# A change to a kernel

A Trainium2 kernel in Tile for eight cores. Each change is traced through the code before it is run; then its result is given, and at the end why.

## The inputs

From the reference program:

~~~python
D_MODEL = 1024
BATCH = 1
SEQ = 512
DEPTH = 2
N_GROUPS = 4
GROUP_WIDTH = D_MODEL // N_GROUPS
D_MIX = N_GROUPS * GROUP_WIDTH
HEAD_DIM = 64
N_HEADS_G = GROUP_WIDTH // HEAD_DIM
RWKV_LORA = 32
RWKV_DECAY_SCALE = math.exp(-0.5)
RWKV_LNX_EPS = 64e-5
RWKV_IN = 3 * GROUP_WIDTH + 2 * RWKV_LORA
RWKV_COLS = RWKV_IN + GROUP_WIDTH
BRANCH_COLS = 4 * GROUP_WIDTH
W_IN_COLS = RWKV_COLS + 3 * BRANCH_COLS
CONV_WIDTH = 3
MOBA_BLOCK = 256
MOBA_TOPK = 3
MOBA_QBLOCK = 128
RET_CHUNK = 128
REL_BUCKETS = 32
REL_MAX_DIST = 128
NORM_EPS = 1e-6
kernel_name = "hymba_style_rwkv7_conv_moba_retnet_hybrid"
_drawn_inputs = setup_float32
def setup_float32(seed: int = 0) -> dict:
    key = jax.random.key(0)
    ks = jax.random.split(key, 17)
    f32 = jnp.float32
    nrm = lambda k, shape: jax.random.normal(k, shape, f32)
    G, L = GROUP_WIDTH, RWKV_LORA
    return {
        "x": nrm(ks[0], (BATCH, SEQ, D_MODEL)),
        "norm_w": 1.0 + 0.02 * nrm(ks[1], (DEPTH, D_MODEL)),
        "w_in": nrm(ks[2], (DEPTH, D_MODEL, W_IN_COLS)) * D_MODEL ** -0.5,
        "w_out": nrm(ks[3], (DEPTH, D_MIX, D_MODEL)) * D_MIX ** -0.5,
        "rwkv_mu": jax.random.uniform(ks[4], (DEPTH, RWKV_IN), f32),
        "rwkv_w0": 0.5 * nrm(ks[5], (DEPTH, G)),
        "rwkv_w2": nrm(ks[6], (DEPTH, L, G)) * 0.5 * L ** -0.5,
        "rwkv_a0": 0.5 * nrm(ks[7], (DEPTH, G)),
        "rwkv_a2": nrm(ks[8], (DEPTH, L, G)) * 0.5 * L ** -0.5,
        "rwkv_k_k": 0.85 + 0.05 * nrm(ks[9], (DEPTH, G)),
        "rwkv_k_a": 1.0 + 0.05 * nrm(ks[10], (DEPTH, G)),
        "rwkv_r_k": 0.1 * nrm(ks[11], (DEPTH, N_HEADS_G, HEAD_DIM)),
        "rwkv_lnx_w": 1.0 + 0.02 * nrm(ks[12], (DEPTH, G)),
        "rwkv_lnx_b": 0.02 * nrm(ks[13], (DEPTH, G)),
        "conv_w": nrm(ks[14], (DEPTH, CONV_WIDTH, G)) * CONV_WIDTH ** -0.5,
        "rel_bias": 0.5 * nrm(ks[15], (REL_BUCKETS, N_HEADS_G)),
        "final_norm_w": 1.0 + 0.02 * nrm(ks[16], (D_MODEL,)),
    }
def setup_float32(seed=0):
    import zlib
    import numpy as np
    out = dict(_drawn_inputs(seed))
    spreads = {}
    factors = {'rwkv_k_k': 8.0,
     'rwkv_lnx_w': 6.953,
     'rwkv_lnx_b': 6.882,
     'final_norm_w': 8.165,
     'rel_bias': 3.522}
    for name, (base, spread) in spreads.items():
        noise = np.random.default_rng([zlib.crc32(name.encode()), seed]).standard_normal(out[name].shape)
        drawn = base * np.exp(spread * noise) if base else spread * noise
        out[name] = __import__('jax').numpy.asarray(drawn.astype(out[name].dtype))
    for name, factor in factors.items():
        out[name] = (out[name] * factor).astype(out[name].dtype)
    return out
def setup_inputs():
    return {k: jnp.asarray(v).astype(jnp.bfloat16) for k, v in setup_float32(0).items()}
~~~

## The kernel

This version passes the check below. Parts that the changes do not touch are left out, as marked.

~~~python
import math
import ml_dtypes
import numpy as np
import concourse.bass as bass
from concourse import mybir
bf = mybir.dt.bfloat16
f32 = mybir.dt.float32
ACT = mybir.ActivationFunctionType
OP = mybir.AluOpType
GROUPS = [list(range(8))]
T, D, L = 512, 1024, 2
C = 64
DECAY = math.exp(-0.5)
NEG = -1.0e30
NP_ = 14
(MU_R, MU_K, MU_V, MU_L, W0, A0, K_K, K_A, R_K, LNW, LNB, CW0, CW1, CW2) = range(NP_)
def input_shard_spec():
    hd = ("core_b", "hbm")
    return {
        "x": (None, ("core_a", "core_b", "hbm"), None),
        "rwkv_w0": (None, hd),
        "rwkv_w2": (None, None, hd),
# ... lines 23 to 32 left out
def _bucket(d):
    d = np.asarray(d)
    df = np.maximum(d, 1).astype(np.float32)
    large = 16 + (np.log(df / np.float32(16)) / np.float32(math.log(8.0)) * np.float32(16)).astype(np.int32)
    large = np.minimum(large, 31)
    return np.where(d < 16, d, large)
def _pack(parts, rows=128):
    offs, arrs, o = {}, [], 0
    for k, v in parts.items():
        offs[k] = (o, v.shape[1])
        arrs.append(v)
        o += v.shape[1]
    return offs, np.concatenate(arrs, 1).astype(ml_dtypes.bfloat16)
def _consts():
    eye = np.eye(128, dtype=np.float32)
    blk = np.zeros((128, 128), np.float32)
# ... lines 49 to 53 left out
    rw = {
# ... lines 55 to 58 left out
        "scanm": np.tile((np.arange(256) % 64 != 0).astype(np.float32), (128, 1)),
# ... lines 60 to 64 left out
    th = (1.0 / (10000.0 ** np.linspace(0.0, 1.0, 32, dtype=np.float32))).astype(np.float32)
# ... lines 66 to 68 left out
    at = {
        "flip": eye[::-1].copy(),
        "swp": swp,
        "cos": np.concatenate([np.ones((64, T)), cs], 0),
        "sin": np.concatenate([np.zeros((64, T)), sn], 0),
    }
# ... lines 75 to 82 left out
def _decay_tables():
    out = np.zeros((4, 128, T), np.float32)
    s = np.arange(128)[:, None]
    t = np.arange(T)[None, :]
    for h in range(4):
        lg = math.log(1.0 - 2.0 ** (-5.0 - h))
        out[h] = np.where(t >= s, np.exp(lg * np.maximum(t - s, 0)), 0.0)
    return out.reshape(512, T).astype(ml_dtypes.bfloat16)
def kernel(tc, ins, outs):
    nc = tc.nc
    V, S, G, PE = nc.vector, nc.scalar, nc.gpsimd, nc.tensor
    pid = nc.partition_id()
    (co, carr), (ro, rarr), (ao, aarr), oarr = _consts()
    NT = max(rarr.shape[1], aarr.shape[1])
# ... lines 97 to 110 left out
    SYNC = mybir.DependencyInfo(mybir.DependencyClass.Sync, mybir.DependencyReason.DATA)
    with contextlib.ExitStack() as es:
        pool = es.enter_context(tc.sbuf_pool(name="glob", bufs=1))
        dpool = es.enter_context(tc.tile_pool(name="dr", bufs=1, space=bass.MemoryType.DRAM))
        def sb(shape, dt, name):
            return pool.tile(shape, dt, name=name)
# ... lines 117 to 127 left out
        nws = [sb([128, 512], bf, f"nw{l}") for l in range(3)]
        def load_nw(l, eng):
            src = ins["norm_w"][l] if l < 2 else ins["final_norm_w"]
            src = src[0:D]
            src = bass.AP(tensor=src.tensor, offset=src.offset, ap=[[512, 2], [0, 64], [1, 512]])
            return [eng.dma_start(out=nws[l][:], in_=src)]
# ... lines 134 to 136 left out
        K = {k: cst[:, o:o + n] for k, (o, n) in co.items()}
# ... lines 138 to 140 left out
        held = []
        def load_w(l, slots, eng, hold=False):
            wv = ins["w_in"][l].rearrange("(k p) c -> p k c", p=128)
            for q in slots:
                rwo = (0, None, 256, 1088, 512, 1344, 832, 1600, 1856)[q]
                ato = (2112, 3136, 2368, 3392, 2624, 3648, 2880, 3904, 2112)[q]
                if q == 1:
                    base = isat * (ato - 768) + isat * h64 + 768
                else:
                    base = h64 + isat * (ato - rwo) + rwo
                i = eng.dma_start(out=wts[l][:, :, q, :], in_=wv[:, :, bass.ds(base, 64)])
                if hold:
                    held.append(i)
        def load_wo(l):
            wov = ins["w_out"][l].rearrange("(a e c p) n -> e a p c n", a=2, e=2, c=4, p=64)
            for e in range(2):
                for a in range(2):
                    held.append(nc.sync.dma_start(out=wos[l][64 * e:64 * e + 64, 4 * a:4 * a + 4, :], in_=wov[e, a]))
# ... lines 159 to 173 left out
        def late_params():
            for p, v in ((LNW, "rwkv_lnx_w"), (LNB, "rwkv_lnx_b")):
                held.append(nc.gpsimd.dma_start(out=prow[:, p, :], in_=ins[v][:, :]))
            held.append(nc.gpsimd.dma_start(out=prow[:, R_K, :], in_=ins["rwkv_r_k"][:, 0, :]))
            held.append(nc.gpsimd.dma_start(out=prow[:, CW0:CW0 + 3, :], in_=ins["conv_w"][:, :, :]))
            held.append(V.tensor_copy(lw[64:128, :, :], lw[0:64, :, :]))
        dect = sb([128, 512], bf, "dect")
        bv = sb([1, 640], bf, "bv")
        bdram = dpool.tile([1, 640], bf, name="bdram")
# ... lines 183 to 185 left out
        hwa = sb([128, 2, 2], f32, "hwa")
        hka = sb([128, 2, 2], f32, "hka")
        cdg = [sb([128, 3, 128], bf, f"cdg{l}") for l in range(L)]
        rblk = [sb([128, 128], bf, f"rblk{l}") for l in range(L)]
        psb0 = tc.psum_pool(name="psb0", bufs=1)
        psb = psb0.__enter__()
        NOSYNC = mybir.DependencyInfo(mybir.DependencyClass.NoSync, mybir.DependencyReason.DATA)
        def prm_cols(psum, lo, hi):
            pps = psum([128, hi - lo, 2], bf)
            for i in range(lo, hi):
                for th in range(2):
                    PE.transpose(pps[64 * th:64 * th + 64, i - lo, :], prow[:, i, :], K["eye"][0:2, 0:2])
            V.tensor_copy(prm[:, lo:hi, :], pps[:])
        def params(psum):
            prm_cols(psum, 0, A0 + 1)
            V.tensor_scalar(omu[:], prm[:, 0:4, :], -1.0, 1.0, OP.mult, OP.add)
            V.tensor_scalar(hwa[:], prm[:, W0:A0 + 1, :], 0.5, None, OP.mult)
        def params2(psum):
            prm_cols(psum, A0 + 1, NP_)
            V.tensor_scalar(hka[:, 0, :], prm[:, K_A, :], 0.5, None, OP.mult)
            V.tensor_scalar(hka[:, 1, :], prm[:, K_A, :], -0.5, 1.0, OP.mult, OP.add)
        def warm(psum, n, rhs=None, after=None):
            if rhs is None:
                rhs = last_pl[0][:].rearrange("p b t -> p (b t)")
            wps_ = psum([128, math.prod(rhs.shape[1:])])
            for i in range(n):
                for d in range(2):
                    m = PE.matmul(wps_[64 * d:64 * d + 64, :], lhsT=K["eye"][:, 64 * d:64 * d + 64], rhs=rhs, start=True, stop=True)
                    if after is not None and i + d == 0:
                        tc.add_manual_dep(m.ins, after.ins.name, NOSYNC, reason="filler behind this")
        last_pl = [None]
        def bias_table(psum):
            for i, (a, b) in enumerate(((0, 512), (512, 640))):
                bps = psum([1, 512])
                PE.matmul(bps[:, 0:b - a], lhsT=rb[:], rhs=oneh[:, a:b], start=True, stop=True)
                S.copy(bv[:, a:b], bps[:, 0:b - a])
            nc.gpsimd.dma_start(out=bdram[:], in_=bv[:])
            bsrc = bdram[0:1, 0:512]
            bsrc = bass.AP(tensor=bsrc.tensor, offset=bsrc.offset, ap=[[1, 128], [1, 512]])
            return nc.gpsimd.dma_start(out=btab[:], in_=bsrc)
        hTs = [[sb([128, 8, 4, 64], bf, f"hT{l}{d}") for d in range(2)] for l in range(L)]
# ... lines 227 to 232 left out
        mhalf = sb([128, 4], f32, "mhalf")
        V.memset(mhalf[:], -0.5)
        QRI = sb([128, 4, 3, 64], bf, "QRI")
        ysq = sb([128, 4, 65], f32, "ysq")
        HPZ = sb([128, 4, 2, 64], f32, "HPZ")
        halo = sb([128, 4], f32, "halo")
        Pt = sb([128, 4, 65], f32, "Pt")
        rsb = sb([128, 512], f32, "rsb")
        qsc = sb([128, 2], f32, "qsc")
        def init_consts():
            V.memset(ysq[:, :, 64:65], 64e-5)
            V.memset(Pt[:, :, 0:1], 1.0)
            V.memset(halo[0:64, :], 0.0)
            V.memset(rsb[0:64, :], 1.0)
            V.memset(qsc[0:64, 0:1], 0.125)
            V.memset(qsc[64:128, 0:1], 1.0)
            V.memset(qsc[0:64, 1:2], 1.0)
            V.memset(qsc[64:128, 1:2], 0.125)
        def rstd(xh, name, psb, split=False):
            ss = [pool.tile([128, 1], f32, name=f"ss{name}{h}") for h in range(2)]
            nps = psb.tile([128, 1], f32, name="nps", tag="p0")
            for h in range(2):
                junk = pool.tile([128, 256], bf, name=f"junk{h}", tag=f"junk{h}")
# ... lines 256 to 260 left out
            warm(lambda sh: psb.tile(sh, f32, name='wm', tag='p2'), 5, K["eye"].unsqueeze(1).broadcast_to([128, 2, 128]), m)
            rst = pool.tile([128, 1], f32, name=f"rst{name}")
            ms = pool.tile([128, 1], f32, name=f"ms{name}")
# ... lines 264 to 266 left out
        def boundary(xh, nw, name, psb, cc, sems, hT, split=False):
            xnw = [pool.tile([128, 256], bf, name=f"xnw{h}", tag=f"xnw{h}") for h in range(2)]
            if not split:
                V.tensor_tensor(xnw[0][:], xh[0], nw[:, 0:256], OP.mult)
            rst, mi, pw = rstd(xh, name, psb, split)
            if split:
                V.tensor_tensor(xnw[0][:], xh[0], nw[:, 0:256], OP.mult)
            x1 = V.tensor_tensor(xnw[1][:], xh[1], nw[:, 256:512], OP.mult)
            if not split:
                tc.add_manual_dep(x1.ins, mi.ins.name, NOSYNC, reason="the mean square goes first")
            rdg = pool.tile([128, 128], bf, name="rdg", tag="rdg")
            V.tensor_scalar(rdg[:], K["eye"], rst[:], None, OP.mult)
            tps = psb.tile([128, 4, 2, 64], f32, name="tps", tag="p1b")
            for b in range(4):
                m2 = PE.matmul(tps[:, b].rearrange("p d t -> p (d t)"), lhsT=xnw[b // 2][:, 128 * (b % 2):128 * (b % 2) + 128], rhs=rdg[:], start=True, stop=True)
            pls = []
            for d in range(2):
                pl = pool.tile([128, 4, 64], bf, name=f"pl{d}{name}")
                c = (S.copy if d == 0 else V.tensor_copy)(pl[:], tps[:, :, d, :])
                pls.append((pl, c))
            for d in range(2):
                cc.remote_dma_broadcast_einops(
                    hT[d][:].rearrange("p r k t -> p r (k t)"), pls[d][0][:].rearrange("p b t -> p (b t)"),
                    remote_sem=sems[d], repeat="R p f -> S p R f")
            for d in range(2):
                cc.wait_inc(sems[d], 16, acquire=[hT[d][:]])
            last_pl[0] = pls[0][0]
            if not split:
                warm(lambda sh: psb.tile(sh, f32, name="wm", tag="p2"), 8, xs[:, 0:256], m2)
            return pls[1][1], pls[0][1], m2, pw
        def rwkv(l, open_exchange):
            hT = hTs[l]
            wt = wts[l]
            def hx(k, th):
                return hT[k // 4][:, 4 * th:4 * th + 4, k % 4, :]
            def P(i):
                return prm[:, i, l:l + 1]
            with contextlib.ExitStack() as e2:
                wp = e2.enter_context(tc.sbuf_pool(name=f"rw{l}", bufs=1))
                pp = e2.enter_context(tc.psum_pool(name=f"rp{l}", bufs=1))
                def w(name, shape=(128, 256), dt=bf):
                    return wp.tile(list(shape), dt, name=f"{name}_{l}")
                cnt = [0, 0]
                def ps(shape, dt=f32):
                    cnt[0] += 1
                    return pp.tile(shape, dt, name=f"ps{cnt[0]}_{l}", tag=f"b{cnt[0] % ring[0]}")
                ring = [6]
                def side(shape, dt=f32):
                    cnt[1] += 1
                    return pp.tile(shape, dt, name=f"sd{cnt[1]}_{l}", tag=f"s{cnt[1] % 2}")
                TH = (slice(0, 64), slice(64, 128))
                def proj(wfn, half, p):
                    for k in range(4 * half, 4 * half + 4):
                        for th in range(2):
                            PE.matmul(p[TH[th]], lhsT=wfn(k), rhs=hx(k, th), start=k == 0, stop=k == 7)
                def side_half(q, half, p):
                    proj(lambda k: wt[:, k, q, :], half, p)
                def mix(p, mi, out):
                    t1 = wp.tile([128, 256], f32, name=f"mx{mi}_{l}")
                    S.activation(t1[:], p[:], ACT.Copy, scale=omu[:, mi, l:l + 1])
                    V.tensor_copy(halo[64:128, mi:mi + 1], p[0:64, 255:256])
                    V.scalar_tensor_tensor(out[:, 1:256], p[:, 0:255], P(mi), t1[:, 1:256], OP.mult, OP.add)
                    V.scalar_tensor_tensor(out[:, 0:1], halo[:, mi:mi + 1], P(mi), t1[:, 0:1], OP.mult, OP.add)
                def v3(t):
                    return t[:].rearrange("p (c t) -> p c t", c=4)
                def dmm(out, lh, rh, start=True, stop=True, cs_=range(4)):
                    for c in cs_:
                        for th in range(2):
                            PE.matmul(out(TH[th], c), lhsT=lh(TH[th], c), rhs=rh(TH[th], c), start=start, stop=stop)
                mask4 = K["mask"].rearrange("p (a t) -> p a t", a=2).unsqueeze(1).broadcast_to([128, 4, 2, 64])
                maskl4 = K["maskl"].unsqueeze(1).broadcast_to([128, 4, 64])
                eye4 = K["eye64"].unsqueeze(1).broadcast_to([128, 4, 64])
                ey = K["eye"]
                if l == 0:
                    G.tensor_copy(QRI[:, :, 2, :], eye4)
                    G.memset(HPZ[:], 0.0)
                warm(ps, 13 if l == 0 else 6)
                man = tc.manual_schedule(engines={mybir.EngineType.PE, mybir.EngineType.Activation, mybir.EngineType.DVE, mybir.EngineType.Pool})
                man.__enter__()
                wfs = [lambda k: wt[:, k, 1, :], lambda k: wt[:, k, 2, :], lambda k: wt[:, k, 0, :], lambda k: wt[:, k, 4, :]]
                lo, pk, pr, pv = [ps([128, 256]) for _ in range(4)]
                for f, p in zip(wfs, (lo, pk, pr, pv)):
                    proj(f, 0, p)
                for f, p in zip(wfs, (lo, pk, pr, pv)):
                    proj(f, 1, p)
                if l == 0:
                    params(ps)
                    warm(ps, 4)
                lm, km, rm, vm = w("lm"), w("km"), w("rm"), w("vm")
                mix(lo, MU_L, lm)
                mix(pk, MU_K, km)
                lt = w("lt")
                i = S.activation(lt[:], lm[:], ACT.Tanh)
                if l == 0:
                    late_loads(i)
                if l == 0:
                    params2(side)
                wps = ps([128, 256])
                aps = ps([128, 256])
                for th in range(2):
                    PE.matmul(wps[TH[th], :], lhsT=lw[64 * th:64 * th + 32, l, :], rhs=lt[64 * th:64 * th + 32, :], start=True, stop=True,
                              tile_position=(64 * th, 64 * th))
                for th in range(2):
                    PE.matmul(aps[TH[th], :], lhsT=lw[64 * th + 32:64 * th + 64, l, :], rhs=lm[64 * th + 32:64 * th + 64, :], start=True, stop=True,
                              tile_position=(64 * th + 32, 64 * th))
                mix(pr, MU_R, rm)
                sq = w("sq")
                S.activation(sq[:], km[:], ACT.Square, scale=P(K_K))
                pbc = side([128, 2, 256])
                pgh = side([128, 2, 256])
                pb, pc, pg, ph = pbc[:, 0], pbc[:, 1], pgh[:, 0], pgh[:, 1]
                side_half(3, 0, pb)
                nps = ps([128, 4])
                for c in range(4):
                    for th in range(2):
                        PE.matmul(nps[TH[th], c:c + 1], lhsT=sq[TH[th], 64 * c:64 * c + 64], rhs=K["blk"][TH[th], 64 * th:64 * th + 1], start=True, stop=True)
                ssb = w("ssb", (128, 4), f32)
                V.tensor_scalar(ssb[:], nps[:], 1e-24, None, OP.max)
                rin = w("rin", (128, 4))
                G.tensor_tensor(rin[:], ssb[:], mhalf[:], OP.pow)
                tw = w("tw", dt=f32)
                S.activation(tw[:], wps[:], ACT.Tanh, bias=hwa[:, 0, l:l + 1], scale=0.5)
                side_half(3, 1, pb)
                side_half(5, 0, pc)
                side_half(5, 1, pc)
                sg = w("sg", dt=f32)
                V.tensor_scalar(sg[:], tw[:], 1.0, None, OP.add)
                cs = w("cs", dt=f32)
                V.tensor_tensor_scan(cs[:], K["scanm"], sg[:], 0.0, OP.mult, OP.add)
                cs3 = cs[:].rearrange("p (c t) -> p c t", c=4)
                ta = w("ta")
                S.activation(ta[:], aps[:], ACT.Tanh, bias=hwa[:, 1, l:l + 1], scale=0.5)
                ff = w("ff")
                S.activation(ff[:], ta[:], ACT.Identity, bias=hka[:, 1, l:l + 1], scale=hka[:, 0, l:l + 1])
                pinv = w("pinv", (128, 4, 64), f32)
                S.activation(pinv[:], cs3, ACT.Exp, scale=0.5 * DECAY)
                S.activation(Pt[:, :, 1:65], cs3, ACT.Exp, scale=-0.5 * DECAY)
                kp = w("kp")
                G.tensor_tensor(kp[:], km[:], ff[:], OP.mult)
                Kt = w("Kt", (128, 4, 64))
                G.tensor_tensor(Kt[:], v3(kp), pinv[:], OP.mult)
                G.tensor_tensor(QRI[:, :, 1, :], v3(rm), Pt[:, :, 1:65], OP.mult)
                v1, v2 = w("v1", dt=f32), w("v2", (128, 257), f32)
                G.memset(v2[0:64, 0:1], 0.0)
                S.activation(v2[:, 1:257], pv[:], ACT.Copy, scale=P(MU_V))
                S.activation(v1[:], pv[:], ACT.Copy, scale=omu[:, MU_V, l:l + 1])
                G.tensor_copy(v2[64:128, 0:1], v2[0:64, 256:257])
                G.tensor_tensor(vm[:], v1[:], v2[:, 0:256], OP.add)
                ab = w("ab")
                V.scalar_tensor_tensor(v3(ab), v3(ta), 1.0, pinv[:], OP.add, OP.mult)
                rinv = ps([128, 256])
                for c in range(4):
                    for th in range(2):
                        PE.matmul(rinv[TH[th], 64 * c:64 * c + 64], lhsT=rin[TH[th], c:c + 1].broadcast_to([64, 64]), rhs=ey[TH[th], 64 * th:64 * th + 64], start=True, stop=True)
                kkn = w("kkn")
                V.scalar_tensor_tensor(kkn[:], km[:], P(K_K), rinv[:], OP.mult, OP.mult)
                nB = w("nB", (128, 4, 64))
                V.scalar_tensor_tensor(nB[:], v3(ab), -0.5, v3(kkn), OP.mult, OP.mult)
                V.tensor_tensor(QRI[:, :, 0, :], v3(kkn), Pt[:, :, 0:64], OP.mult)
                pbs, tcg, pcs, c3 = w("pbs"), w("tcg"), w("pcs"), w("c3")
                tg, pgc = w("tg"), w("pgc")
                cc_ = w("cc", (128, 258))
                cu = w("cu", (128, 258))
                side_half(6, 0, pg)
                side_half(6, 1, pg)
                side_half(7, 0, ph)
                S.copy(pbs[:], pb)
                S.copy(cc_[:, 2:258], pc)
                S.activation(tg[:], pg, ACT.Tanh, scale=0.5)
                n1p = ps([128, 4, 64])
                dmm(lambda s, c: n1p[s, c], lambda s, c: QRI[s, c, 0, :], lambda s, c: nB[s, c])
                N1 = w("N1", (128, 4, 64))
                V.tensor_tensor(N1[:], n1p[:], maskl4, OP.mult)
                MK = w("MK", (128, 4, 2, 64))
                kps = ps([128, 4, 2, 64])
                dmm(lambda s, c: kps[s, c], lambda s, c: Kt[s, c], lambda s, c: QRI[s, c, 0:2, :])
                V.tensor_tensor(MK[:], kps[:], mask4, OP.mult)
                tq = ps([128, 4, 64], bf)
                for c in range(4):
                    for th in range(2):
                        PE.transpose(tq[TH[th], c, :], QRI[TH[th], c, 0, :], ey[TH[th], 64 * th:64 * th + 64])
                X0 = w("X0", (128, 4, 2, 64))
                S.copy(X0[:, :, 0, :], tq[:])
                ntp = ps([128, 4, 64], bf)
                for c in range(4):
                    for th in range(2):
                        PE.transpose(ntp[TH[th], c, :], N1[TH[th], c, :], ey[TH[th], 64 * th:64 * th + 64])
                NT = w("NT", (128, 4, 64))
                S.copy(NT[:], ntp[:])
                Vt = w("Vt", (128, 4, 64))
                tv = ps([128, 4, 64])
                vm3 = v3(vm)
                for c in range(4):
                    for th in range(2):
                        PE.matmul(tv[TH[th], c, :], lhsT=vm3[TH[th], c, :], rhs=K["vcen"][TH[th], :], start=True, stop=True)
                S.copy(Vt[:], tv[:])
                Ktok = w("Ktok", (128, 4, 64))
                MB = w("MB", (128, 4, 2, 64))
                def tok_major(dst, src):
                    t_ = ps([128, 4, 64], bf)
                    for c in range(4):
                        for th in range(2):
                            PE.transpose(t_[TH[th], c, :], src[TH[th], c, :], ey[TH[th], 64 * th:64 * th + 64])
                    S.copy(dst, t_[:])
                def arb():
                    ab_ = ps([128, 4, 64])
                    dmm(lambda s, c: ab_[s, c], lambda s, c: nB[s, c], lambda s, c: QRI[s, c, 1, :])
                    V.tensor_tensor(MB[:, :, 0, :], ab_[:], mask4[:, :, 1, :], OP.mult)
                xprev = [X0[:, 0:2]]
                xa = lambda s, c: X0[s, c]
                def square(lev, Pn, PT_):
                    q1 = ps([128, 4, 64])
                    dmm(lambda s, c: q1[s, c], lambda s, c: Pn[s, c, :], lambda s, c: PT_[s, c, :])
                    P1 = w(f"P1{lev}", (128, 4, 64))
                    V.tensor_copy(P1[:], q1[:])
                    P0 = None
                    if lev < 4:
                        q0 = ps([128, 4, 64])
                        dmm(lambda s, c: q0[s, c], lambda s, c: PT_[s, c, :], lambda s, c: Pn[s, c, :])
                        P0 = w(f"P0{lev}", (128, 4, 64))
                        S.copy(P0[:], q0[:])
                    return P0, P1
                def apply(lev, xacc, PT_):
                    xpa, xpb = ps([128, 2, 2, 64]), ps([128, 2, 2, 64])
                    na, nb = w(f"Xa{lev}", (128, 2, 2, 64)), w(f"Xb{lev}", (128, 2, 2, 64))
                    for c in range(4):
                        for th in range(2):
# ... lines 494 to 496 left out
                            if c >= 2:
                                PE.matmul(o, lhsT=ey[s, 64 * th:64 * th + 64], rhs=xacc(s, c), start=False, stop=True)
                    V.tensor_tensor(na[:], xpa[:], xprev[0], OP.add)
                    S.copy(nb[:], xpb[:])
                    xprev[0] = na[:]
                    return lambda s, c: (na, nb)[c // 2][s, c % 2]
                Pn, PT_ = N1, NT
                Pq = square(0, Pn, PT_)
                av = ps([128, 4, 64])
                dmm(lambda s, c: av[s, c], lambda s, c: MK[s, c, 0, :], lambda s, c: Vt[s, c, :])
                S.copy(X0[:, :, 1, :], av[:])
                side_half(7, 1, ph)
                rk, gs = w("rk"), w("gs")
                gl, bg, bon = w("gl"), w("bg"), w("bon")
                G.tensor_tensor(rk[:], rm[:], kp[:], OP.mult)
                pcg_, bov = None, None
                for lev in range(5):
                    nxt = square(lev + 1, *Pq) if lev < 4 else None
                    xa = apply(lev, xa, PT_)
                    PT_ = Pq[1]
                    Pq = nxt
                    if lev == 0:
                        tok_major(Ktok[:], Kt)
                        tok_major(MB[:, :, 1, :], nB)
                        V.tensor_scalar(rblk[l][:], K["blk"], P(R_K), None, OP.mult)
                        S.copy(pgc[:], pg)
                    if lev == 1:
                        arb()
                        S.activation(tg[:], tg[:], ACT.Copy, bias=1.0)
                        S.copy(cu[:, 2:258], ph)
                        G.tensor_tensor(gs[:], tg[:], pgc[:], OP.mult)
                        G.tensor_scalar(gl[:], gs[:], P(LNW), 0.5, OP.mult, OP.mult)
                        G.tensor_tensor(cu[:, 2:258], cu[:, 2:258], cc_[:, 2:258], OP.mult)
                        G.memset(cu[0:64, 0:2], 0.0)
                        G.tensor_copy(cu[64:128, 0:2], cu[0:64, 256:258])
                    if lev >= 1 and lev < 4:
                        V.tensor_scalar(cdg[l][:, lev - 1, :], K["eye"], P(CW0 + lev - 1), None, OP.mult)
                    if lev == 4 and l == 0:
                        open_exchange()
                    if lev == 2:
                        pcg_ = side([128, 2, 256])
                        pcg, bo = pcg_[:, 0], pcg_[:, 1]
                        side_half(8, 0, pcg)
                    if lev == 3:
                        side_half(8, 1, pcg)
                        S.activation(tcg[:], pcg, ACT.Tanh, scale=0.5)
                xa = apply(5, xa, PT_)
                def ZW(s, c, a):
                    return xa(s, c)[:, a, :]
# ... lines 546 to 548 left out
                SG = w("SG", (128, 4, 2, 64))
                def gfmm(c):
                    for th in range(2):
                        s = TH[th]
                        o = (gfa, gfb)[c // 2][s, c % 2]
                        PE.matmul(o, lhsT=ZW(s, c, 0), rhs=MB[s, c, :, :], start=True, stop=c < 2)
                        if c >= 2:
                            PE.matmul(o, lhsT=ey[s, 64 * th:64 * th + 64], rhs=QRI[s, c, 1:3, :], start=False, stop=True)
# ... lines 557 to 569 left out
                def FG(s, c, a):
                    return (FGa, FGb)[c // 2][s, c % 2, a, :]
# ... lines 572 to 585 left out
                yT = pp.tile([128, 4, 64], f32, name=f"yT_{l}", tag="b4")
                yp = pp.tile([128, 4, 64], f32, name=f"yp_{l}", tag="b5")
                ring[0] = 4
                def yterm(n, th, c):
                    s = TH[th]
                    first = c == 0 and n == 0
                    last = n == (1 if th == 0 and c == 0 else 2)
                    a, b = ((lambda: (MK[s, c, 1, :], Vt[s, c, :])), (lambda: (MB[s, c, 0, :], ZW(s, c, 1))), (lambda: (FG(s, c, 0), Sx(th, c))))[n]()
                    PE.matmul(yp[s, c], lhsT=a, rhs=b, start=first, stop=last, skip_group_check=True)
                    PE.matmul(yT[s, c], lhsT=b, rhs=a, start=first, stop=last, skip_group_check=True)
                H1 = TH[1]
                S1 = w("S1", (128, 4, 64))
                def Sx(th, c):
                    return SG[TH[0], c, 0, :] if th == 0 else S1[TH[1], c, :]
# ... lines 600 to 620 left out
                GT = w("GT", (128, 3, 64))
# ... lines 622 to 650 left out
        def attn(l, open_exchange):
            hT = hTs[l]
            wt = wts[l]
            with contextlib.ExitStack() as e2:
                wp = e2.enter_context(tc.sbuf_pool(name=f"at{l}", bufs=1))
                pp = e2.enter_context(tc.psum_pool(name=f"ap{l}", bufs=1))
                def w(name, shape=(128, 512), dt=bf):
                    return wp.tile(list(shape), dt, name=f"{name}_{l}")
                cnt = [0]
                ring = [0]
                def ps(shape, dt=f32):
                    cnt[0] += 1
                    return pp.tile(shape, dt, name=f"as{cnt[0]}_{l}", tag=f"b{cnt[0] % 7}")
                U = slice(64, 128)
# ... lines 665 to 670 left out
                def proj_half(p, q, half):
                    for k in range(4 * half, 4 * half + 4):
                        PE.matmul(p[:], lhsT=wt[:, k, 2 * q:2 * q + 2, :].rearrange("p a b -> p (a b)"), rhs=hall(k), start=k == 0, stop=k == 7)
# ... lines 674 to 681 left out
                def rot_a(r, name):
                    sp = ps([128, 512])
                    PE.matmul(sp[U, :], lhsT=K["swp"][U, 64:128], rhs=r[U, :], start=True, stop=True)
                    t1, t2 = w(name + "1"), w(name + "2")
                    G.tensor_tensor(t1[U, :], r[U, :], K["cos"][U, :], OP.mult)
                    V.tensor_tensor(t2[U, :], sp[U, :], K["sin"][U, :], OP.mult)
                    return t1, t2
                def rot_b(t, name):
                    ro = w(name + "3")
                    V.tensor_tensor(ro[U, :], t[0][U, :], t[1][U, :], OP.add)
                    return ro
                pvt = ps([128, 4, 128])
                def vproj(tt):
                    for k in range(8):
                        for e in range(2):
                            PE.matmul(pvt[64 * e:64 * e + 64, tt, :], lhsT=hT[k // 4][:, 2 * tt + e, k % 4, :], rhs=wt[:, k, 4:6, :], start=k == 0, stop=k == 7)
                scs, mxs, exs, ens = {}, {}, {}, {}
                PT = w("PT", (128, 4, 512))
                def score(i):
                    n = 128 * (i + 1)
                    sc = ps([128, 512])
                    PE.matmul(sc[:, 0:n], lhsT=K["flip"], rhs=btab[:, 512 - n:512], start=True, stop=False)
                    PE.matmul(sc[:, 0:n], lhsT=qr[0:64, 128 * i:128 * i + 128], rhs=kr[0:64, 0:n], start=False, stop=True)
                    scs[i] = sc
                def soft(i):
                    n = 128 * (i + 1)
                    mx = w(f"mx{i}", (128, 1), f32)
                    V.tensor_reduce(mx[:], scs[i][:, 0:n], mybir.AxisListType.X, OP.max, negate=True)
                    ex = w(f"ex{i}", (128, n))
                    sm = w(f"sm{i}", (128, 1), f32)
                    S.activation(ex[:], scs[i][:, 0:n], ACT.Exp, bias=mx[:], accum_out=sm[:])
                    exs[i] = (ex, sm)
                def normp(i):
                    n = 128 * (i + 1)
                    ex, sm = exs[i]
                    rc = w(f"rc{i}", (128, 1), f32)
                    V.reciprocal(rc[:], sm[:])
                    en = w(f"en{i}", (128, n))
                    V.tensor_scalar(en[:], ex[:], rc[:], None, OP.mult)
                    ens[i] = en
                def trans(i):
                    tp = ps([128, 4, 128], bf)
                    for kb in range(i + 1):
                        PE.transpose(tp[:, kb, :], ens[i][:, 128 * kb:128 * kb + 128], K["eye"])
                    (V.tensor_copy if i % 2 == 0 else S.copy)(PT[:, 0:i + 1, 128 * i:128 * i + 128], tp[:, 0:i + 1, :])
# ... lines 727 to 740 left out
                RT = w("RT", (128, 4, 512))
# ... lines 742 to 754 left out
                po = pp.tile([128, 512], f32, name=f"po_{l}", tag="b7")
# ... lines 756 to 793 left out
        for p, v in ((K_K, "rwkv_k_k"), (K_A, "rwkv_k_a")):
            i = nc.gpsimd.dma_start(out=prow[:, p, :], in_=ins[v][:, :])
            tc.add_manual_dep(i.ins, pw.ins.name, NOSYNC, reason="behind the first norm")
        late_params()
        load_w(0, [3, 5], nc.sync, hold=True)
        held.append(nc.sync.dma_start(out=tcst[:, NT1:NT], in_=tdram[bass.ds(isat * 128, 128), NT1:NT]))
        load_w(0, [6, 7, 8], nc.sync, hold=True)
        held.append(nc.sync.dma_start(out=dect[:], in_=ddram[bass.ds((pid % 4) * 128, 128), :]))
        held.extend(load_nw(1, nc.sync))
        def late_loads(after):
            n = len(held)
            load_wo(0)
            load_w(1, [1, 2, 0, 4, 3, 5, 6, 7, 8], nc.sync, hold=True)
            held.extend(load_nw(2, nc.sync))
            load_wo(1)
            for i in held[n:]:
                tc.add_manual_dep(i.ins, after.ins.name, SYNC, reason="behind the loads of this layer")
        for i in held:
            tc.add_manual_dep(i.ins, plc.ins.name, SYNC, reason="after the first exchange starts")
        psb0.__exit__(None, None, None)
        plf = last_pl[0]
        def layers(mixer, cc):
# ... lines 816 to 818 left out
            def open_exchange():
                cc.remote_dma_broadcast_einops(first[:], warmup8[:], remote_sem=cc.sems[6], repeat="R p f -> S p R f")
                cc.wait_inc(cc.sems[6], 16, acquire=[first[:]])
            for l in range(L):
                mixer(l, open_exchange)
                yall = yalls[l]
                cc.remote_dma_broadcast_einops(yall[:], ymine[:], remote_sem=cc.sems[l], rearrange="R p (S t) -> S p R t")
                cc.wait_inc(cc.sems[l], 16, acquire=[yall[:]])
                psbc = tc.psum_pool(name=f"psb{l + 1}{an}", bufs=1)
                psb = psbc.__enter__()
                ops_ = [psb.tile([128, 256], f32, name=f"ops{h}", tag=("p1", "p3")[h]) for h in range(2)]
                for h in range(2):
                    for n, xa in enumerate(xadd):
                        for d in range(2):
                            PE.matmul(ops_[h][64 * d:64 * d + 64, :], lhsT=K["eye"][:, 64 * d:64 * d + 64], rhs=xa[h], start=n == 0, stop=False)
                for h in range(2):
                    for r in range(8):
# ... lines 836 to 838 left out
                warm(lambda sh: psb.tile(sh, f32, name="wm", tag="p2"), 2, xs[:, 0:256], m)
                xh = [o[:] for o in ops_]
                if l == 0:
                    boundary(xh, nws[1], f"1{an}", psb, cc, cc.sems[2:4], hTs[1])
                    his, los = [], []
                    for h in range(2):
                        xhi = sb([128, 256], bf, f"xhi{h}{an}")
                        S.copy(xhi[:], xh[h])
                        xlo = sb([128, 256], bf, f"xlo{h}{an}")
                        V.tensor_tensor(xlo[:], xh[h], xhi[:], OP.subtract)
                        his.append(xhi[:])
                        los.append(xlo[:])
                    xadd = [his, los]
                else:
                    rst, _, _ = rstd(xh, f"2{an}", psb)
                    for d in range(2):
                        h = sb([128, 256], bf, f"hn{d}{an}")
                        V.scalar_tensor_tensor(h[:], xh[d], rst[:], nws[2][:, 256 * d:256 * d + 256], OP.mult, OP.mult)
                        cc.remote_dma_broadcast_einops(fin[d][:], h[:], remote_sem=cc.sems[4 + d], repeat="R p f -> S p R f")
                    for d in range(2):
                        cc.wait_inc(cc.sems[4 + d], 16, acquire=[fin[d][:]])
                psbc.__exit__(None, None, None)
        with tc.collective(replica_groups=GROUPS, shared_outs=[yalls[0][:], yalls[1][:], hTs[1][0][:], hTs[1][1][:], fin[0][:], fin[1][:], first[:]], sems=7) as cc:
# ... lines 862 to 870 left out
~~~

## The check

Each version is built for the chip and then run in the instruction-level simulator with its race detector on. The run must end, and the outputs must be finite and agree with the reference within bounds. A version can fail by a data race, a semaphore race, a deadlock, NaN or inf, wrong values, a read of memory that it has not written, or a refusal by the build. The simulator fills memory that was never written with NaN and refuses most reads of bytes that still belong to an earlier tile. Tile gives a tile its slot at its first write; tiles of one tag take their slots in the order in which the code first writes them, while other ready work may be reordered; a deadlock over slots is found when the kernel is built.

## Change 1, to the kernel above

~~~diff
--- before.py
+++ after.py
@@ -323,10 +323,10 @@
                     proj(lambda k: wt[:, k, q, :], half, p)
                 def mix(p, mi, out):
                     t1 = wp.tile([128, 256], f32, name=f"mx{mi}_{l}")
+                    V.tensor_copy(halo[64:128, mi:mi + 1], p[0:64, 255:256])
                     S.activation(t1[:], p[:], ACT.Copy, scale=omu[:, mi, l:l + 1])
-                    V.tensor_copy(halo[64:128, mi:mi + 1], p[0:64, 255:256])
                     V.scalar_tensor_tensor(out[:, 1:256], p[:, 0:255], P(mi), t1[:, 1:256], OP.mult, OP.add)
-                    V.scalar_tensor_tensor(out[:, 0:1], halo[:, mi:mi + 1], P(mi), t1[:, 0:1], OP.mult, OP.add)
+                    G.tensor_scalar(out[:, 0:1], halo[:, mi:mi + 1], P(mi), t1[:, 0:1], OP.mult, OP.add)
                 def v3(t):
                     return t[:].rearrange("p (c t) -> p c t", c=4)
                 def dmm(out, lh, rh, start=True, stop=True, cs_=range(4)):
@@ -343,24 +343,33 @@
                 warm(ps, 13 if l == 0 else 6)
                 man = tc.manual_schedule(engines={mybir.EngineType.PE, mybir.EngineType.Activation, mybir.EngineType.DVE, mybir.EngineType.Pool})
                 man.__enter__()
-                wfs = [lambda k: wt[:, k, 1, :], lambda k: wt[:, k, 2, :], lambda k: wt[:, k, 0, :], lambda k: wt[:, k, 4, :]]
-                lo, pk, pr, pv = [ps([128, 256]) for _ in range(4)]
-                for f, p in zip(wfs, (lo, pk, pr, pv)):
-                    proj(f, 0, p)
-                for f, p in zip(wfs, (lo, pk, pr, pv)):
-                    proj(f, 1, p)
+                pk, lo, pr, pv = [ps([128, 256]) for _ in range(4)]
+                for q, p in ((2, pk), (1, lo), (0, pr)):
+                    side_half(q, 0, p)
+                for q, p in ((2, pk), (1, lo), (0, pr)):
+                    side_half(q, 1, p)
+                side_half(4, 0, pv)
                 if l == 0:
                     params(ps)
+                    params2(side)
                     warm(ps, 4)
                 lm, km, rm, vm = w("lm"), w("km"), w("rm"), w("vm")
+                mix(pk, MU_K, km)
                 mix(lo, MU_L, lm)
-                mix(pk, MU_K, km)
+                sq = w("sq")
+                S.activation(sq[:], km[:], ACT.Square, scale=P(K_K))
+                nps = ps([128, 4])
+                for c in range(4):
+                    for th in range(2):
+                        PE.matmul(nps[TH[th], c:c + 1], lhsT=sq[TH[th], 64 * c:64 * c + 64], rhs=K["blk"][TH[th], 64 * th:64 * th + 1], start=True, stop=True)
+                ssb = w("ssb", (128, 4), f32)
+                V.tensor_scalar(ssb[:], nps[:], 1e-24, None, OP.max)
+                rin = w("rin", (128, 4))
+                G.tensor_tensor(rin[:], ssb[:], mhalf[:], OP.pow)
                 lt = w("lt")
                 i = S.activation(lt[:], lm[:], ACT.Tanh)
                 if l == 0:
                     late_loads(i)
-                if l == 0:
-                    params2(side)
                 wps = ps([128, 256])
                 aps = ps([128, 256])
                 for th in range(2):
@@ -369,40 +378,41 @@
                 for th in range(2):
                     PE.matmul(aps[TH[th], :], lhsT=lw[64 * th + 32:64 * th + 64, l, :], rhs=lm[64 * th + 32:64 * th + 64, :], start=True, stop=True,
                               tile_position=(64 * th + 32, 64 * th))
-                mix(pr, MU_R, rm)
-                sq = w("sq")
-                S.activation(sq[:], km[:], ACT.Square, scale=P(K_K))
+                side_half(4, 1, pv)
                 pbc = side([128, 2, 256])
                 pgh = side([128, 2, 256])
                 pb, pc, pg, ph = pbc[:, 0], pbc[:, 1], pgh[:, 0], pgh[:, 1]
-                side_half(3, 0, pb)
-                nps = ps([128, 4])
-                for c in range(4):
-                    for th in range(2):
-                        PE.matmul(nps[TH[th], c:c + 1], lhsT=sq[TH[th], 64 * c:64 * c + 64], rhs=K["blk"][TH[th], 64 * th:64 * th + 1], start=True, stop=True)
-                ssb = w("ssb", (128, 4), f32)
-                V.tensor_scalar(ssb[:], nps[:], 1e-24, None, OP.max)
-                rin = w("rin", (128, 4))
-                G.tensor_tensor(rin[:], ssb[:], mhalf[:], OP.pow)
                 tw = w("tw", dt=f32)
                 S.activation(tw[:], wps[:], ACT.Tanh, bias=hwa[:, 0, l:l + 1], scale=0.5)
-                side_half(3, 1, pb)
-                side_half(5, 0, pc)
-                side_half(5, 1, pc)
+                ta = w("ta")
+                S.activation(ta[:], aps[:], ACT.Tanh, bias=hwa[:, 1, l:l + 1], scale=0.5)
+                ff = w("ff")
+                S.activation(ff[:], ta[:], ACT.Identity, bias=hka[:, 1, l:l + 1], scale=hka[:, 0, l:l + 1])
                 sg = w("sg", dt=f32)
                 V.tensor_scalar(sg[:], tw[:], 1.0, None, OP.add)
                 cs = w("cs", dt=f32)
                 V.tensor_tensor_scan(cs[:], K["scanm"], sg[:], 0.0, OP.mult, OP.add)
                 cs3 = cs[:].rearrange("p (c t) -> p c t", c=4)
-                ta = w("ta")
-                S.activation(ta[:], aps[:], ACT.Tanh, bias=hwa[:, 1, l:l + 1], scale=0.5)
-                ff = w("ff")
-                S.activation(ff[:], ta[:], ACT.Identity, bias=hka[:, 1, l:l + 1], scale=hka[:, 0, l:l + 1])
+                mix(pr, MU_R, rm)
+                rinv = ps([128, 256])
+                for c in range(4):
+                    for th in range(2):
+                        PE.matmul(rinv[TH[th], 64 * c:64 * c + 64], lhsT=rin[TH[th], c:c + 1].broadcast_to([64, 64]), rhs=ey[TH[th], 64 * th:64 * th + 64], start=True, stop=True)
+                kp = w("kp")
+                G.tensor_tensor(kp[:], km[:], ff[:], OP.mult)
                 pinv = w("pinv", (128, 4, 64), f32)
                 S.activation(pinv[:], cs3, ACT.Exp, scale=0.5 * DECAY)
                 S.activation(Pt[:, :, 1:65], cs3, ACT.Exp, scale=-0.5 * DECAY)
-                kp = w("kp")
-                G.tensor_tensor(kp[:], km[:], ff[:], OP.mult)
+                side_half(3, 0, pb)
+                side_half(3, 1, pb)
+                side_half(5, 0, pc)
+                kkn = w("kkn")
+                V.scalar_tensor_tensor(kkn[:], km[:], P(K_K), rinv[:], OP.mult, OP.mult)
+                abk = w("abk")
+                V.scalar_tensor_tensor(abk[:], ta[:], 1.0, kkn[:], OP.add, OP.mult)
+                nB = w("nB", (128, 4, 64))
+                V.scalar_tensor_tensor(nB[:], v3(abk), -0.5, pinv[:], OP.mult, OP.mult)
+                V.tensor_tensor(QRI[:, :, 0, :], v3(kkn), Pt[:, :, 0:64], OP.mult)
                 Kt = w("Kt", (128, 4, 64))
                 G.tensor_tensor(Kt[:], v3(kp), pinv[:], OP.mult)
                 G.tensor_tensor(QRI[:, :, 1, :], v3(rm), Pt[:, :, 1:65], OP.mult)
@@ -412,47 +422,27 @@
                 S.activation(v1[:], pv[:], ACT.Copy, scale=omu[:, MU_V, l:l + 1])
                 G.tensor_copy(v2[64:128, 0:1], v2[0:64, 256:257])
                 G.tensor_tensor(vm[:], v1[:], v2[:, 0:256], OP.add)
-                ab = w("ab")
-                V.scalar_tensor_tensor(v3(ab), v3(ta), 1.0, pinv[:], OP.add, OP.mult)
-                rinv = ps([128, 256])
-                for c in range(4):
-                    for th in range(2):
-                        PE.matmul(rinv[TH[th], 64 * c:64 * c + 64], lhsT=rin[TH[th], c:c + 1].broadcast_to([64, 64]), rhs=ey[TH[th], 64 * th:64 * th + 64], start=True, stop=True)
-                kkn = w("kkn")
-                V.scalar_tensor_tensor(kkn[:], km[:], P(K_K), rinv[:], OP.mult, OP.mult)
-                nB = w("nB", (128, 4, 64))
-                V.scalar_tensor_tensor(nB[:], v3(ab), -0.5, v3(kkn), OP.mult, OP.mult)
-                V.tensor_tensor(QRI[:, :, 0, :], v3(kkn), Pt[:, :, 0:64], OP.mult)
                 pbs, tcg, pcs, c3 = w("pbs"), w("tcg"), w("pcs"), w("c3")
                 tg, pgc = w("tg"), w("pgc")
                 cc_ = w("cc", (128, 258))
                 cu = w("cu", (128, 258))
-                side_half(6, 0, pg)
-                side_half(6, 1, pg)
-                side_half(7, 0, ph)
+                n1p, ntp = ps([128, 4, 64]), ps([128, 4, 64])
+                dmm(lambda s, c: n1p[s, c], lambda s, c: QRI[s, c, 0, :], lambda s, c: nB[s, c])
+                dmm(lambda s, c: ntp[s, c], lambda s, c: nB[s, c], lambda s, c: QRI[s, c, 0, :])
+                N1, NT = w("N1", (128, 4, 64)), w("NT", (128, 4, 64))
+                V.tensor_tensor(N1[:], n1p[:], maskl4, OP.mult)
+                V.tensor_tensor(NT[:], ntp[:], mask4[:, :, 0, :], OP.mult)
                 S.copy(pbs[:], pb)
-                S.copy(cc_[:, 2:258], pc)
-                S.activation(tg[:], pg, ACT.Tanh, scale=0.5)
-                n1p = ps([128, 4, 64])
-                dmm(lambda s, c: n1p[s, c], lambda s, c: QRI[s, c, 0, :], lambda s, c: nB[s, c])
-                N1 = w("N1", (128, 4, 64))
-                V.tensor_tensor(N1[:], n1p[:], maskl4, OP.mult)
+                side_half(5, 1, pc)
                 MK = w("MK", (128, 4, 2, 64))
                 kps = ps([128, 4, 2, 64])
                 dmm(lambda s, c: kps[s, c], lambda s, c: Kt[s, c], lambda s, c: QRI[s, c, 0:2, :])
-                V.tensor_tensor(MK[:], kps[:], mask4, OP.mult)
                 tq = ps([128, 4, 64], bf)
                 for c in range(4):
                     for th in range(2):
                         PE.transpose(tq[TH[th], c, :], QRI[TH[th], c, 0, :], ey[TH[th], 64 * th:64 * th + 64])
                 X0 = w("X0", (128, 4, 2, 64))
                 S.copy(X0[:, :, 0, :], tq[:])
-                ntp = ps([128, 4, 64], bf)
-                for c in range(4):
-                    for th in range(2):
-                        PE.transpose(ntp[TH[th], c, :], N1[TH[th], c, :], ey[TH[th], 64 * th:64 * th + 64])
-                NT = w("NT", (128, 4, 64))
-                S.copy(NT[:], ntp[:])
                 Vt = w("Vt", (128, 4, 64))
                 tv = ps([128, 4, 64])
                 vm3 = v3(vm)
@@ -502,10 +492,13 @@
                     return lambda s, c: (na, nb)[c // 2][s, c % 2]
                 Pn, PT_ = N1, NT
                 Pq = square(0, Pn, PT_)
+                V.tensor_tensor(MK[:], kps[:], mask4, OP.mult)
+                side_half(6, 0, pg)
                 av = ps([128, 4, 64])
                 dmm(lambda s, c: av[s, c], lambda s, c: MK[s, c, 0, :], lambda s, c: Vt[s, c, :])
                 S.copy(X0[:, :, 1, :], av[:])
-                side_half(7, 1, ph)
+                S.copy(cc_[:, 2:258], pc)
+                side_half(6, 1, pg)
                 rk, gs = w("rk"), w("gs")
                 gl, bg, bon = w("gl"), w("bg"), w("bon")
                 G.tensor_tensor(rk[:], rm[:], kp[:], OP.mult)
@@ -518,19 +511,23 @@
                     if lev == 0:
                         tok_major(Ktok[:], Kt)
                         tok_major(MB[:, :, 1, :], nB)
-                        V.tensor_scalar(rblk[l][:], K["blk"], P(R_K), None, OP.mult)
+                        side_half(7, 0, ph)
+                        S.activation(tg[:], pg, ACT.Tanh, scale=0.5)
                         S.copy(pgc[:], pg)
+                        G.tensor_scalar(rblk[l][:], K["blk"], P(R_K), None, OP.mult)
+                        for j in range(3):
+                            G.tensor_scalar(cdg[l][:, j, :], K["eye"], P(CW0 + j), None, OP.mult)
                     if lev == 1:
                         arb()
+                        side_half(7, 1, ph)
                         S.activation(tg[:], tg[:], ACT.Copy, bias=1.0)
+                        G.tensor_tensor(gs[:], tg[:], pgc[:], OP.mult)
+                    if lev == 2:
                         S.copy(cu[:, 2:258], ph)
-                        G.tensor_tensor(gs[:], tg[:], pgc[:], OP.mult)
                         G.tensor_scalar(gl[:], gs[:], P(LNW), 0.5, OP.mult, OP.mult)
                         G.tensor_tensor(cu[:, 2:258], cu[:, 2:258], cc_[:, 2:258], OP.mult)
                         G.memset(cu[0:64, 0:2], 0.0)
                         G.tensor_copy(cu[64:128, 0:2], cu[0:64, 256:258])
-                    if lev >= 1 and lev < 4:
-                        V.tensor_scalar(cdg[l][:, lev - 1, :], K["eye"], P(CW0 + lev - 1), None, OP.mult)
                     if lev == 4 and l == 0:
                         open_exchange()
                     if lev == 2:
@@ -839,13 +836,15 @@
                 warm(lambda sh: psb.tile(sh, f32, name="wm", tag="p2"), 2, xs[:, 0:256], m)
                 xh = [o[:] for o in ops_]
                 if l == 0:
-                    boundary(xh, nws[1], f"1{an}", psb, cc, cc.sems[2:4], hTs[1])
+                    pc1, pc0, _, _ = boundary(xh, nws[1], f"1{an}", psb, cc, cc.sems[2:4], hTs[1])
                     his, los = [], []
                     for h in range(2):
                         xhi = sb([128, 256], bf, f"xhi{h}{an}")
-                        S.copy(xhi[:], xh[h])
+                        c = S.copy(xhi[:], xh[h])
+                        tc.add_manual_dep(c.ins, pc0.ins.name, NOSYNC, reason="behind the exchange")
                         xlo = sb([128, 256], bf, f"xlo{h}{an}")
-                        V.tensor_tensor(xlo[:], xh[h], xhi[:], OP.subtract)
+                        c = V.tensor_tensor(xlo[:], xh[h], xhi[:], OP.subtract)
+                        tc.add_manual_dep(c.ins, pc1.ins.name, NOSYNC, reason="behind the exchange")
                         his.append(xhi[:])
                         los.append(xlo[:])
                     xadd = [his, los]
~~~

### Trace

1. Hunks in order.
 - `mix`: the halo copy moves ahead of the ACT copy, and the column-0 step goes from DVE `scalar_tensor_tensor` to `G.tensor_scalar` with two pointer scalars.
 - Projections: the order is now pk, lo, pr, and pv is split, with its second half after `aps`. `params2(side)` moves up. `mix(pk)` precedes `mix(lo)`. `sq`, `nps`, `ssb`, `rin` move ahead of `wps`, `aps`.
 - Middle: `mix(pr)` moves after `ta`, `ff`, `cs`; `rinv`, `kkn`, `nB` move earlier; `abk` replaces `ab`.
 - `NT` now comes from a second matmul, `ntp` in f32, rather than a transpose.
 - `MK`, `cc_` and the side halves 5, 6, 7 move later; `rblk`, `cdg` move to Pool.
 - Layer end: manual NoSync edges from the two pl copies to the xhi and xlo writes.

2. Is the Pool form in `mix` legal? `G.tensor_scalar(out[:, 0:1], halo[:, mi:mi + 1], P(mi), t1[:, 0:1], ...)` reads `halo` (f32, SBUF), `prm` and `t1` (f32, SBUF). The Trainium skill's PSUM page bars GpSimd from PSUM, and none of these operands is there. The Vector page wants two [P,1] scalars to share a dtype; the allocation of `prm` is left out, so that point is not judged. The arithmetic, halo·mu + t1, equals the old one. `halo[0:64]` is zeroed in `init_consts`, and rows 64 to 127 of column mi are written by the copy just above.

3. Do the projections still read the right weights? `side_half(q, half, p)` uses `wt[:, k, q, :]`; q = 2, 1, 0, 4 for pk, lo, pr, pv agree with the removed list. k runs 0 to 3 and then 4 to 7, start at 0 and stop at 7. Each tile is alone in its bank, so one group's start does not clear another's bits. pv is complete before its readers `v2` and `v1`. These close.

4. PSUM tags. `ps` gives `b{cnt % 6}`, with `bufs=1`, and `side` gives `s{cnt % 2}`. Count for l = 0 in the old order: warm 1 (b1); lo, pk, pr, pv 2 to 5 (b2, b3, b4, b5); `params` 6 (b0); warm 7 (b1); wps 8 (b2, over lo); aps 9 (b3, over pk); nps 10 (b4, over pr). In the old text `mix(lo)` and `mix(pk)` precede wps and aps, and `mix(pr, MU_R, rm)` precedes nps.

5. Count for l = 0 in the new order: warm 1 (b1); pk 2 (b2); lo 3 (b3); pr 4 (b4); pv 5 (b5); `params` calls `prm_cols` once, 6 (b0); `params2(side)` takes a side tag; warm 7 (b1). Then nps is 8 (b2, over pk), wps 9 (b3, over lo), aps 10 (b4, over pr), rinv 11 (b5, over pv).
 - nps over pk: `mix(pk)` comes before it, so b2 frees.
 - wps over lo: `mix(lo)` comes before it, so b3 frees.
 - aps over pr: the readers of pr are all in `mix(pr, MU_R, rm)`, which now stands after `cs3`, well past the aps matmuls.

6. Can pr free b4 before aps needs it, though it is later in the text? All of this is inside `tc.manual_schedule` for PE, Activation, DVE and Pool, so each of those engines keeps the written order. PE's aps matmul needs b4, hence every accessor of pr done, including `S.activation(t1[:], p[:], ACT.Copy, ...)` of `mix(pr)` on ACT. On ACT the order is tw, then `S.activation(ta[:], aps[:], ACT.Tanh, ...)`, then ff, then that t1. `ta` reads aps, so it waits on PE's aps matmul. The chain is: aps matmul → release of pr → ACT t1 of pr → ACT ta ahead of it → aps matmul. That is a cycle, with no timing in it. The DVE reader `scalar_tensor_tensor(out[:, 1:256], p[:, 0:255], ...)` needs t1 too and hangs on the same link.

7. Could the shared slot be avoided? pr is first written by `side_half(0, 0, pr)`, before aps, so it holds b4 first, and one tag with one buffer has no second slot. `ring[0]` stays 6 until it is set to 4 far below. `cnt` is created per call of `rwkv`, so the count starts at zero. Every `warm` calls `psum` once, outside its loops. The count of 10 for aps therefore stands.

8. rinv over pv at l = 0: pv's readers `v2` and `v1` are written after rinv. On ACT they follow pinv and Pt, which need cs; neither needs rinv, and PE's second pv half precedes rinv. This reuse is out of order but has no cycle of its own in the printed lines. It adds nothing to step 6.

9. Layer 1, where `params` and the second warm are absent: pk 2, lo 3, pr 4, pv 5, nps 6 (b0), wps 7 (b1), aps 8 (b2, over pk), rinv 9 (b3, over lo), n1p 10 (b4, over pr), ntp 11 (b5, over pv). All old readers come earlier here, so only layer 0 is caught.

10. Remaining places, briefly. Side tags at l = 0: `params2` s1, pbc s0, pgh s1, pcg s0; `pbs` and `cc_` read pbc before lev 2. Each of pbc and pgh holds two groups of 1 KiB in a 2 KiB bank; 3 finishes before 5 starts and 6 before 7, so no start clears an open sum. kps is 14 (b2) and is read by `MK` right after `square(0)` takes 17 and 18. `nB`, now through `abk`, gives −0.5·(ta+1)·kkn·pinv, the old product regrouped. ntp has the operands of n1p swapped, its transpose; the mask tables are in the left-out part of `_consts`. `rblk` and `cdg` read SBUF only and are written at lev 0.

11. At the layer end, `boundary` returns `pls[1][1]` (DVE) and `pls[0][1]` (ACT), unpacked as pc1, pc0; the edges tie ACT to ACT and DVE to DVE, later to earlier. No loop is closed there.

12. Weighing: the b4 cycle between aps and `mix(pr)` in layer 0 holds on every schedule, since ACT and PE keep written order, and a deadlock over slots is found at build time, ahead of any numeric question. One unseen point, the dtype of `prm`, is not shown to fail. The forecast is a deadlock.

Verdict before the run: it deadlocks (chance of passing: 4 in 100).

### Result

The version deadlocked.

~~~text
concourse.bass_interp.DeadlockException: Deadlock detected!
Tile ps10_0_444 (needed by I-447, InstMatmult from kernel.py::379) is waiting for a slot of tag 'b4' of pool 'rp0' (bufs=1); all of that tag's slots are held by ps4_0_291.
If the tiles on a line above must be live at the same time, raise bufs= for their tag or give some of them another tag.
Core 0, ins I-448, InstMatmult from kernel.py::379 deadlocked waiting for instruction I-447, InstMatmult from kernel.py::379 to start in instruction I-448
Core 0, ins I-449, InstMatmult from kernel.py::321 deadlocked waiting for instruction I-448, InstMatmult from kernel.py::379 to start in instruction I-449
Core 0, ins I-450, InstMatmult from kernel.py::321 deadlocked waiting for instruction I-449, InstMatmult from kernel.py::321 to start in instruction I-450
Core 0, ins I-451, InstMatmult from kernel.py::321 deadlocked waiting for instruction I-450, InstMatmult from kernel.py::321 to start in instruction I-451
Core 0, ins I-454, InstMatmult from kernel.py::321 deadlocked waiting for instruction I-453, InstMatmult from kernels/tile_own_a
~~~

## Trying a fix

Steps 5 and 6 found this fault: `ps10_0_444` is `aps`, and `ps4_0_291` is `pr`, holding `b4` of `rp0`. The last message line is cut. A repair must put `mix(pr, MU_R, rm)` before `ta` on ACT; before `wps` also puts pr's readers ahead of its successor.

~~~diff
--- before.py
+++ after.py
@@ -371,4 +371,5 @@
                 if l == 0:
                     late_loads(i)
+                mix(pr, MU_R, rm)
                 wps = ps([128, 256])
                 aps = ps([128, 256])
@@ -394,5 +395,4 @@
                 V.tensor_tensor_scan(cs[:], K["scanm"], sg[:], 0.0, OP.mult, OP.add)
                 cs3 = cs[:].rearrange("p (c t) -> p c t", c=4)
-                mix(pr, MU_R, rm)
                 rinv = ps([128, 256])
                 for c in range(4):
~~~

ACT, DVE and Pool now reach `mix(pr)` after `lt`, `ssb` and `rin`, none of which needs `aps`, so `b4` frees. Tile counts are unchanged. `rinv` still takes `b5` before `v2` and `v1` in the text, but ACT reaches both without `rinv`. The remaining risk is a hidden fault in unseen tables or in the dtype of `prm`, or a race the deadlock concealed; the printed lines show none. Chance of passing: 85 in 100.

The patched version passed the check.

The run confirms that `aps` now gets its slot; it was not run on a chip. The patch cures the fault. It gives up the late place of `mix(pr, MU_R, rm)`, after `cs`. "A repair must put `mix(pr, MU_R, rm)` before `ta`" is too strong: the message also offers "give some of them another tag". By the printed order, directly before `ta` would also break the chain; that place was not run.

## Why change 1 failed

The deciding rule is one live tile per single-buffer tag; it comes from `bufs=1` in the code and from the message. Inside `tc.manual_schedule` ACT keeps the written order, as the deadlock bears out, so a reader of the old tile cannot pass a reader of the new one. Before the change the tenth tile of layer 0 was `nps`, placed after `mix(pr, MU_R, rm)`, and that order protected the slot.

On a chip. The build stops while the instructions are being ordered, so no program exists and nothing reaches a chip.

The trace in hindsight. The deciding work was step 5's count joined to step 6's chain, and both hold. Step 6 leaned on `tc.manual_schedule` keeping written order, which the printed code does not spell out; the deadlock supports it.

The patched version's pass settles for the checker step 2's open doubt over the dtype of `prm` and step 10's mask tables, left out in `_consts`. It bears out step 8 as well: the patch leaves the tile counts alone, so in layer 0 `rinv` still takes `b5` over `pv`, with `v2` and `v1` later in the text, and the run ends.

To carry over. When a change moves a tile's readers later, or adds, removes or reorders allocations from a counter-driven ring of tags, recount each layer's tile-to-tag map. Then check that no access to the old tile waits for an instruction that needs the new one, whether by its place on an in-order engine or by its data, directly or through other instructions.
